# A change to a kernel

A Trainium2 kernel in raw Bass. Each change is traced through the code before it is run; then its result is given, and at the end why.

## The inputs

From the reference program:

~~~python
D_MODEL = 1024
BATCH = 1
SEQ = 512
DEPTH = 1
GRID_W = 64
CTX_LEN = 256
D_FF = 2816
MACARON_WEIGHT = 0.5
S5_WIDTH = 512
S5_GROUP = 16
S5_GROUPS = S5_WIDTH // S5_GROUP
S5_STATE = 64
GLA_HEADS = 4
GLA_DK = 64
GLA_DV = 128
GLA_KEY = GLA_HEADS * GLA_DK
GLA_VAL = GLA_HEADS * GLA_DV
GLA_GATE_RANK = 16
GLA_GATE_NORM = 16.0
GLA_CHUNK = 64
N_DIR = 2
N_BRANCH = 2
N_MOD = 9
RMS_EPS = 1e-6
D_IN = S5_WIDTH + 2 * GLA_KEY + 2 * GLA_VAL + N_DIR * GLA_GATE_RANK + N_BRANCH * D_MODEL
kernel_name = 'hybrid_s5_gla_macaron_dit_layer'
f32 = jnp.float32
~~~

The reference program's inputs, by name, type and shape:

~~~text
x: float32 [1, 512, 1024]
c: float32 [1, 1024]
ctx: float32 [1, 256, 1024]
c_ctx: float32 [1024]
ada_w: float32 [1, 1024, 9216]
ada_b: float32 [1, 9216]
ffn1_norm: float32 [1, 1024]
ffn1_w_gate: float32 [1, 1024, 2816]
ffn1_w_up: float32 [1, 1024, 2816]
ffn1_w_down: float32 [1, 2816, 1024]
mix_norm: float32 [1, 1024]
w_in: float32 [1, 1024, 4128]
s5_lambda_re: float32 [1, 2, 32, 64]
s5_lambda_im: float32 [1, 2, 32, 64]
s5_log_dt: float32 [1, 2, 32]
s5_b_re: float32 [1, 2, 32, 64, 16]
s5_b_im: float32 [1, 2, 32, 64, 16]
s5_c_re: float32 [1, 2, 32, 16, 64]
s5_c_im: float32 [1, 2, 32, 16, 64]
s5_d: float32 [1, 512]
s5_glu_w: float32 [1, 512, 512]
s5_glu_b: float32 [1, 512]
s5_out: float32 [1, 512, 1024]
gla_gate_up: float32 [1, 2, 16, 256]
gla_gate_b: float32 [1, 2, 256]
gla_norm: float32 [1, 512]
gla_out: float32 [1, 512, 1024]
w_o: float32 [1, 1024, 1024]
ffn2_norm: float32 [1, 1024]
ffn2_w_gate: float32 [1, 1024, 2816]
ffn2_w_up: float32 [1, 1024, 2816]
ffn2_w_down: float32 [1, 2816, 1024]
final_norm: float32 [1024]
~~~

## The kernel

This version passes the check below. Parts that the changes do not touch are left out, as marked.

~~~python
from contextlib import ExitStack
import math
import numpy as np
import concourse.bass as bass
from concourse import mybir
F32 = mybir.dt.float32
F32R = mybir.dt.float32r
I32 = mybir.dt.int32
ALU = mybir.AluOpType
ACT = mybir.ActivationFunctionType
AX = mybir.AxisListType
P = 128
D = 1024
KD = D // P
FF = 2816
NL, NC = 512, 256
NT = NL + NC
# ... lines 18 to 22 left out
CH = 8
# ... lines 24 to 27 left out
RANK = 16
# ... lines 29 to 33 left out
SEG = 4
NSEG = FF // P // SEG
TAIL = FF // P - NSEG * SEG
# ... lines 37 to 43 stand in the diff
    for name, count in parts:
        table[name] = n
        n += count
# ... lines 47 to 58 stand in the diff
PI_3 = float(np.float32(TWO_PI - PI_1 - PI_2))
ROUND = 12582912.0
PI_MAX = 3.1415925
def build(nc, a, out):
# ... lines 63 to 69 left out
    def place(name, shape, dt, at=None):
        size = int(np.prod(shape[1:])) * 4
        off = top[0] if at is None else at
        t = nc.alloc_sbuf_tensor_at(name, shape, dt, offset=off)
        if at is None:
            top[0] += (size + 63) // 64 * 64
        assert off + size <= nc.sbuf_usable_end, (name, off + size)
        return t
    KB = 1024
    w_raw = place("w_raw", [P, SLOTS, 1024], F32)
    w_hi = place("w_hi", [P, SLOTS, 1024], F32R)
    w_lo = place("w_lo", [P, SLOTS, 1024], F32R)
    h_at = top[0]
    h_hi = place("h_hi", [P, KD, NT], F32R)
    h_lo = place("h_lo", [P, KD, NT], F32R)
# ... lines 85 to 87 left out
    ones = place("ones", [P, P], F32)
    vecs = place("vecs", [P, P], F32)
    vt = place("vt", [P, P], F32)
    mod = place("mod", [P, NADA, 2], F32)
    amul = place("amul", [P, 3, KD, 2], F32)
    cs = place("cs", [P, KD, 2], F32)
    eps = place("eps", [P, 1], F32)
# ... lines 95 to 104 left out
    act_hi = place("act_hi", [P, SEG, NT], F32R)
    act_lo = place("act_lo", [P, SEG, NT], F32R)
    silu = place("silu", [P, 2, NT], F32)
# ... lines 108 to 114 stand in the diff
        size = int(np.prod(shape[1:])) * 4
        t = place(name, shape, dt, at=m[0])
# ... lines 117 to 126 left out
    glr = mix("glr", [2 * RANK, NT])
# ... lines 128 to 186 left out
    def lat(j):
        return ps[:, 2 * (j % 4), :]
    def ctx_(j):
# ... lines 190 to 205 stand in the diff
        def sem(name):
            return es.enter_context(nc.semaphore(name))
        job_done = sem("job_done")
# ... lines 209 to 218 stand in the diff
        silu_c = sem("silu_c")
        cols_ok = sem("cols_ok")
        act_hi_ok = sem("act_hi_ok")
        act_lo_ok = sem("act_lo_ok")
        sq_ok = sem("sq_ok")
        ssq_ok = sem("ssq_ok")
        rms_ok = sem("rms_ok")
        rstd_ok = sem("rstd_ok")
        xn_ok = sem("xn_ok")
        h_hi_ok = sem("h_hi_ok")
        h_ok = sem("h_ok")
# ... lines 230 to 276 left out
        def wait_read(eng, j):
            if j >= 4:
                eng.wait_ge(slot_read[j % 4], j // 4)
        def was_read(eng, j):
            eng.wait_ge(slot_read[j % 4], j // 4 + 1)
        def is_done(eng, j):
            eng.wait_ge(job_done, j + 1)
        SHIFT, SCALE_, GATE = 0, 1, 2
        @block.sync
        def _(sp):
            def unit(n, src, view):
                s = n % 4 if isinstance(n, int) else None
                sp.wait_ge(w_split, n + 1)
# ... lines 290 to 307 stand in the diff
                wd_src = wd.rearrange("(k p) c -> p k c", p=P)
                def seg(i, tiles):
                    n = first + i * (2 * SEG + 4)
                    for v in range(2 * tiles):
                        s = (first + v) % 4
                        sp.wait_ge(w_split, n + v + 1)
# ... lines 314 to 324 stand in the diff
                        sp.dma_start(raw(s, tiles, 256), wd_src[:, bass.ds(i * SEG, tiles), 256 * v:256 * v + 256])\
                            .then_inc(w_here[s], 16)
                with sp.Fori(0, NSEG) as i:
                    seg(i, SEG)
                seg(NSEG, TAIL)
# ... lines 330 to 337 left out
            sp.wait_ge(xn_ok, 2 * KD)
            sp.dma_start(x_scr, x[:, :, 0:NL]).then_inc(x_spilled, 16)
# ... lines 340 to 369 left out
            for q in range(8):
                n = UNIT["merge"] + q
                c0 = 256 * (q // 2)
# ... lines 373 to 383 left out
            for q in range(8):
                n = UNIT["wo"] + q
                if q == 1:
                    is_done(sp, JOB["merge"] + 15)
                    sp.dma_start(x[:, :, 0:NL], x_scr).then_inc(x_back, 16)
                unit(n, w_o[:, :, P * q:P * q + P], raw(n % 4, KD, P))
            ffn(UNIT["ffn2"], "ffn2", False)
            for t in range(4):
                sp.wait_ge(outc_ok, t + 1)
                sp.dma_start(out[0, P * t:P * t + P, :], out_sb[:, t % 2, :]).then_inc(out_done[t % 2], 16)
            for s in range(2):
                sp.wait_ge(out_done[s], 32)
        @block.gpsimd
        def _(pool):
            pool.sem_inc(w_split, 4)
            pool.memset(ident[:, :], 0.0).then_inc(pool_own, 1)
            pool.memset(ones[:, :], 1.0).then_inc(consts, 1)
            pool.memset(eps[:, :], EPS).then_inc(consts, 1)
            pool.memset(halfpi[:, :], math.pi / 2).then_inc(consts, 1)
# ... lines 403 to 437 stand in the diff
                    pool.memset(tri[:, :, :], 1.0).then_inc(pool_own, 1)
# ... lines 439 to 442 left out
                                       pattern=[[1, P]], channel_multiplier=-1).then_inc(masks_ok, 1)
# ... lines 444 to 457 stand in the diff
                                             stop=(i == len(terms) - 1 and q == 2))
                return last
            def wv(s, k, c):
                return [w[:, s, 0:k * c].rearrange("p (k c) -> p k c", k=k) for w in (w_hi, w_lo)]
# ... lines 462 to 465 left out
            transpose(lat(JOB["vec"])[:, 0:P], vecs[:, :]).then_inc(job_done, 1)
# ... lines 467 to 470 left out
            transpose(lat(j)[:, DG:2 * DG], lam_in[:, 1, :]).then_inc(job_done, 1)
# ... lines 472 to 485 left out
            for b in range(8):
# ... lines 487 to 492 left out
                last.then_inc(job_done, 1)
# ... lines 494 to 497 left out
                for g in range(8):
                    o = (lat if g < 4 else ctx_)(j)[0:GC, P * (g % 4):P * (g % 4) + P]
                    last = pe.matmul(o, bb[:, 8 * b + g, :],
# ... lines 501 to 519 stand in the diff
                norm_count[0] += 1
                wait_read(pe, j)
                for q in range(nb):
                    c = slice(512 * q, min(512 * q + 512, n))
                    last = pe.matmul((lat, ctx_)[q](j)[:, 0:c.stop - c.start], ones[:, :], ssq[:, c],
# ... lines 525 to 542 stand in the diff
                            if two:
                                mv = [(h_hi[:, k, 384 * q:384 * q + 384], h_lo[:, k, 384 * q:384 * q + 384],
                                       (lat, ctx_)[q](j)[:, 0:384]) for q in range(2)]
# ... lines 546 to 566 stand in the diff
                        if v == 0:
                            pe.wait_ge(act_lo_ok, act_base + tiles + i * SEG)
                        wh, wl = wv(s, tiles, 256)
                        for q in range(2):
                            j = js.down(2 * v + q)
                            slot_free(j)
                            terms = []
                            for k in range(tiles):
                                mv = [(act_hi[:, k, 0:NL], act_lo[:, k, 0:NL], lat(j))]
                                if two:
# ... lines 577 to 597 stand in the diff
                    if t == 0:
                        pe.wait_ge(w_split, n + 8)
                    wait_read(pe, j)
                    terms = []
                    for k in range(KD):
                        s = (n + k // 2) % 4
# ... lines 604 to 612 stand in the diff
                    pe.wait_ge(w_split, n + t + 5)
                    wait_read(pe, j)
                    wh, wl = wv((n + t) % 4, KD, c)
                    terms = []
                    for k in range(KD):
                        mv = [(h_hi[:, k, 0:NL], h_lo[:, k, 0:NL], lat(j)[0:c, :])]
                        if toks == NT:
# ... lines 620 to 626 stand in the diff
            tall_jobs(UNIT["q"], JOB["q"], 2, NL)
            for b in range(8):
# ... lines 629 to 636 left out
                last.then_inc(job_done, 1)
# ... lines 638 to 668 left out
            for b in range(8):
# ... lines 670 to 672 left out
                for q in range(4):
                    g = 4 * b + q
                    o = lat(j)[0:LCH, P * q:P * q + P]
                    c0 = NC // CH
# ... lines 677 to 683 left out
            for c in range(4):
# ... lines 685 to 691 left out
                last.then_inc(job_done, 1)
            pe.wait_ge(yl_ok, 4)
            for q in range(2):
                n = UNIT["glu"] + q
                pe.wait_ge(w_split, n + 5)
                wh, wl = wv(n % 4, 4, 256)
                for h in range(2):
                    j = JOB["glu"] + 2 * q + h
# ... lines 700 to 706 stand in the diff
                for d in range(2):
# ... lines 708 to 712 left out
                    last.then_inc(job_done, 1)
# ... lines 714 to 719 left out
                    last.then_inc(job_done, 1)
# ... lines 721 to 762 left out
            for c in range(4):
# ... lines 764 to 767 left out
                last.then_inc(job_done, 1)
            pe.wait_ge(yb_ok, 4)
            pe.wait_ge(yal_ok, 4)
            for q in range(8):
                n = UNIT["merge"] + q
                pe.wait_ge(w_split, n + 5)
                wh, wl = wv(n % 4, 4, 256)
                yh, yl = ((ya_hi, ya_lo), (yb_hi, yb_lo))[q % 2]
                for h in range(2):
                    j = JOB["merge"] + 2 * q + h
# ... lines 778 to 784 stand in the diff
                pe.wait_ge(w_split, n + 5)
                wait_read(pe, j)
# ... lines 787 to 796 stand in the diff
                j = JOB["out"] + t
                wait_read(pe, j)
                for k in range(KD):
                    last = transpose((lat if k < 4 else ctx_)(j)[:, P * (k % 4):P * (k % 4) + P],
                                     x[:, k, P * t:P * t + P])
                last.then_inc(job_done, 1)
        @block.scalar
        def _(act):
            own = [0]
            def link(ins):
                own[0] += 1
                ins.then_inc(act_own, 1)
                act.wait_ge(act_own, own[0])
# ... lines 810 to 837 left out
            for v, row in enumerate((104, 112)):
                ins = act.activation(cs[:, :, v], vt[:, row:row + 8], ACT.Silu)
# ... lines 840 to 843 left out
            for h in range(2):
                j = JOB["ct"] + h
                is_done(act, j)
                act.activation(cm[:, 32 * h:32 * h + 32, :].rearrange("p g c -> p (g c)"), lat(j), ACT.Copy,
                               scale=1.0).then_inc(s5_act, 1)
# ... lines 849 to 858 left out
            for b in range(8):
# ... lines 860 to 863 left out
                act.activation(bt_sb[:, 0, :, :].rearrange("p (h g) c -> p h (g c)", h=2), both(j, 512), ACT.Copy)\
                    .then_inc(slot_read[j % 4], 1)
# ... lines 866 to 875 left out
            def norm(q, j, n):
                for k in range(KD):
# ... lines 878 to 924 stand in the diff
                j = JOB["u"] + s
                is_done(act, j)
                act.activation(u_tok[:, :, s, :], lat(j)[0:NCH, :].rearrange("p (g c) -> p g c", c=GC), ACT.Copy)\
                    .then_inc(slot_read[j % 4], 1)
            act.wait_ge(gla_c, 1)
            for d in range(2):
                act.dma_start(gate_up[RANK * d:RANK * d + RANK, d, :], a["gla_gate_up"][0, d]).then_inc(small_in, 16)
# ... lines 932 to 935 left out
            def evac_tokens(j, dst, n, rows, scale=1.0):
                is_done(act, j)
                ins = act.activation(w_major(dst[:, 0:NL]), row_major(lat(j)[0:rows, :]), ACT.Copy, scale=scale)
                if n == NT:
                    ins = act.activation(dst[:, NL:NT], ctx_(j)[0:rows, 0:NC], ACT.Copy)
# ... lines 941 to 1007 left out
            for ti in range(2):
                for d in range(2):
# ... lines 1010 to 1012 left out
                    dst = g_a[:, :].rearrange("p (b c) -> p b c", b=2)
# ... lines 1014 to 1038 left out
                for t in range(4):
                    is_done(act, j)
                    act.activation(o_sb[:, t, 2 * DV * ti:2 * DV * ti + 2 * DV], lat(j)[:, 0:2 * DV], ACT.Copy)\
                        .then_inc(slot_read[j % 4], 1)
                    was_read(act, j)
                    act.sem_inc(o_ok, 1)
                    j += 1
            act.wait_ge(o_rs, 1)
            act.activation(oms[:, :], oms[:, :], ACT.Sqrt, bias=eps[:, :], scale=1.0 / DV).then_inc(o_rs, 1)
            for c in range(4):
                j = JOB["ybt"] + c
                was_read(act, j)
                act.activation(yb_hi[:, c, :], r_sb[:, c, :], ACT.Copy).then_inc(ybh_ok, 1)
            for t in range(KD):
# ... lines 1053 to 1059 stand in the diff
                is_done(act, j)
                if t >= 2:
                    act.wait_ge(out_done[t % 2], 16)
                act.activation(out_sb[:, t % 2, :].rearrange("p (b c) -> p b c", b=2), both(j, 512), ACT.Copy)\
                    .then_inc(slot_read[j % 4], 1)
                was_read(act, j)
                act.sem_inc(outc_ok, 1)
        @block.vector
        def _(dve):
            own = [0]
            def link(ins):
                own[0] += 1
                ins.then_inc(dve_own, 1)
                dve.wait_ge(dve_own, own[0])
            TT, TS, STT = dve.tensor_tensor, dve.tensor_scalar, dve.scalar_tensor_tensor
# ... lines 1075 to 1142 left out
                dve.sem_inc(slot_read[(JOB["ct"] + h) % 4], 1)
            for b in range(8):
# ... lines 1145 to 1171 left out
                for half in range(2):
                    gh = slice(g0 + 4 * half, g0 + 4 * half + 4)
                    src = (lat, ctx_)[half](j)[0:GC, :].rearrange("p (g t c) -> p g t c", g=4, c=GC)
                    if fwd:
                        ins = dve.tensor_copy(kf[:, gh, 7:15, :], src)
                    else:
                        dve.tensor_copy(kf[:, gh, 0:7, :], src[:, :, 0:7, :])
                        ins = TT(kf[:, gh, 7, :], src[:, :, 7, :], kf[:, gh, 7, :], ALU.add)
                ins.then_inc(slot_read[j % 4], 1)
                was_read(dve, j)
            tmp = ptmp[0:GC, :, :, :].rearrange("p a b c -> p (a b c)")[:, 0:G * GC].rearrange("p (g c) -> p g c", g=G)
# ... lines 1183 to 1207 stand in the diff
                    for k in range(KD):
                        STT(x[:, k, 0:n], x[:, k, 0:n], vt[:, 96 + k:97 + k], rstd[:, 0:n], ALU.mult, ALU.mult)\
                            .then_inc(fin_ok, 1)
                    return
# ... lines 1212 to 1250 stand in the diff
                            dst, sl = (t[:, f_ % 2, :].rearrange("p (b c) -> p b c", b=2) for t in (gu, silu))
# ... lines 1252 to 1267 stand in the diff
                        g = 24 * q + 16 + k
                        ins = STT(x[:, k, 0:NL], lat(j), mod[:, g, 0:1], x[:, k, 0:NL], ALU.mult, ALU.add)
                        if n == NT:
# ... lines 1271 to 1280 stand in the diff
            scale_cols(2, 88)
            norm(1, JOB["norm1"], NT)
            for q in range(4):
                was_read(dve, JOB["xs"] + 12 + q)
            def step(jj, count, first=False):
# ... lines 1286 to 1289 left out
                if not first:
                    dve.wait_ge(scan_step, count)
# ... lines 1292 to 1299 left out
            with dve.Fori(0, 31) as i:
                for q in range(3):
                    jj = i * 3 + (2 + q)
                    count = i * 15 + (5 + 5 * q)
# ... lines 1304 to 1415 left out
            for t in range(KD):
# ... lines 1417 to 1422 left out
                TT(mt[:, t % 2, 0, :], lat(ja), gates[:, t % 2, 0, :], ALU.mult).then_inc(slot_read[ja % 4], 1)
                is_done(dve, jb)
                TT(mt[:, t % 2, 1, :], lat(jb), gates[:, t % 2, 1, :], ALU.mult).then_inc(slot_read[jb % 4], 1)
                was_read(dve, ja)
                was_read(dve, jb)
                TT(mt[:, t % 2, 2, :], mt[:, t % 2, 0, :], mt[:, t % 2, 1, :], ALU.add).then_inc(m32_ok, 1)
                dve.wait_ge(m32_ok, t + 1)
                dve.wait_ge(mh_ok, t + 1)
                TT(m_lo[:, t, :], mt[:, t % 2, 2, :], m_hi[:, t, :].bitcast(F32), ALU.subtract).then_inc(m_ok, 1)
            dve.wait_ge(x_back, 16)
            for k in range(KD):
                j = JOB["wo"] + k
# ... lines 1435 to 1440 stand in the diff
_INS = ['x', 'c', 'ctx', 'c_ctx', 'ada_w', 'ada_b', 'ffn1_norm', 'ffn1_w_gate', 'ffn1_w_up', 'ffn1_w_down', 'mix_norm',
        'w_in', 's5_lambda_re', 's5_lambda_im', 's5_log_dt', 's5_b_re', 's5_b_im', 's5_c_re', 's5_c_im', 's5_d',
# ... lines 1443 to 1459 left out
~~~

## The check

Each version is built for the chip and then run in the instruction-level simulator with its race detector on. The run must end, and the outputs must be finite and agree with the reference within bounds. A version can fail by a data race, a semaphore race, a deadlock, NaN or inf, wrong values, a read of memory that it has not written, or a refusal by the build. The simulator fills memory that was never written with NaN and refuses most reads of bytes that still belong to an earlier tile.

## Change 1, to the kernel above

~~~diff
--- before.py
+++ after.py
@@ -37,7 +37,10 @@
 SLOTS = 4
 FFN_UNITS = NSEG * (2 * SEG + 4) + 2 * TAIL + 4
 FFN_JOBS = NSEG * (2 * SEG + KD) + 2 * TAIL + KD
-ADA_JOBS = 2 * (SEG * NSEG + TAIL)
+ADA_START = 3
+ADA_RING = 4
+JSEG = 2 * SEG + KD
+USEG = 2 * SEG + 4
 UNIT, JOB = {}, {}
 def _number(table, parts):
     n = 0
@@ -47,12 +50,25 @@
     table["end"] = n
 _number(UNIT, [("ffn1", FFN_UNITS), ("u", 4), ("glr", 1), ("k", 2), ("q", 2), ("v", 4), ("r", 4), ("ga", 8),
                ("gb", 8), ("glu", 2), ("merge", 8), ("wo", 8), ("ffn2", FFN_UNITS)])
-_number(JOB, [("vec", 1), ("lam", 1), ("ct", 2), ("x", KD), ("prep", 16), ("ada", 1), ("norm0", 1), ("ffn1", FFN_JOBS + ADA_JOBS),
+_number(JOB, [("vec", 1), ("lam", 1), ("ct", 2), ("x", KD), ("prep", 16), ("ada", ADA_START), ("norm0", 1), ("ffn1", FFN_JOBS),
               ("norm1", 1), ("u", CH), ("glr", 1), ("k", 2), ("q", 2), ("ut", 8), ("xs", 16), ("v", 4), ("vt", 6), ("r", 4),
               ("ga", 8), ("gb", 8), ("y", 8), ("yt", 4), ("glu", 4), ("gla", 32), ("ybt", 4), ("merge", 16),
               ("wo", KD), ("norm2", 1), ("ffn2", FFN_JOBS), ("norm3", 1), ("out", 4)])
 NADA = 9 * KD
-ADA0 = 2 * KD
+def last_user(n):
+    for name in ("glr", "k", "q", "v", "r", "ga", "gb", "wo"):
+        if UNIT[name] <= n < UNIT[name] + {"glr": 1, "k": 2, "q": 2, "v": 4, "r": 4}.get(name, 8):
+            return JOB[name] + n - UNIT[name]
+    for name in ("glu", "merge"):
+        if UNIT[name] <= n < UNIT[name] + {"glu": 2, "merge": 8}[name]:
+            return JOB[name] + 2 * (n - UNIT[name]) + 1
+    if UNIT["u"] <= n < UNIT["u"] + 4:
+        return JOB["u"] + CH - 1
+    for name in ("ffn1", "ffn2"):
+        v = n - UNIT[name] - NSEG * USEG
+        if 0 <= v < 2 * TAIL + 4:
+            return JOB[name] + NSEG * JSEG + (v if v < 2 * TAIL else 2 * TAIL + 2 * (v - 2 * TAIL) + 1)
+    raise ValueError(n)
 TWO_PI = 2 * math.pi
 PI_1 = 6.28125
 PI_2 = float(np.float32(np.round((TWO_PI - PI_1) * 2**20) / 2**20))
@@ -108,7 +124,8 @@
     gu = place("gu", [P, 2, NT], F32)
     ssq = place("ssq", [P, NT], F32)
     rstd = place("rstd", [P, NT], F32)
-    ada_w = place("ada_w", [P, 2, 1024], F32)
+    ada_w = place("ada_w", [P, ADA_RING, D], F32)
+    ada_acc = place("ada_acc", [P, 2, D], F32)
     ffn_end = top[0]
     m = [scratch_at]
     def mix(name, shape, dt=F32):
@@ -190,16 +207,14 @@
         return ps[:, 2 * (j % 4) + 1, :]
     def both(j, n):
         return ps[:, 2 * (j % 4):2 * (j % 4) + 2, 0:n]
-    def ada_cols(j, n):
-        return lat(j)[:, 0:2 * n].rearrange("p (t v) -> p t v", v=2)
+    def ada_cols(j, c0=0):
+        return lat(j)[:, c0:c0 + 2 * KD].rearrange("p (t v) -> p t v", v=2)
+    ADA_COL = 384
     class Seg:
-        def __init__(self, jobs, tiles, ada):
-            self.jobs, self.step = jobs, 2 if ada else 1
-            self.down0 = 2 * tiles * self.step
+        def __init__(self, jobs, tiles):
+            self.jobs, self.down0 = jobs, 2 * tiles
         def gu(self, v):
-            return self.jobs + v * self.step
-        def ada(self, v):
-            return self.jobs + v * self.step + 1
+            return self.jobs + v
         def down(self, k):
             return self.jobs + self.down0 + k
     with ExitStack() as es:
@@ -209,10 +224,9 @@
         slot_read = [sem(f"slot_read{s}") for s in range(4)]
         w_here = [sem(f"w_here{s}") for s in range(4)]
         w_split = sem("w_split")
-        w_used = sem("w_used")
         hi_made = sem("hi_made")
-        ada_here = [sem(f"ada_here{s}") for s in range(2)]
-        ada_used = sem("ada_used")
+        ada_here = [sem(f"ada_here{s}") for s in range(ADA_RING)]
+        acc_ok = sem("acc_ok")
         consts = sem("consts")
         small_in = sem("small_in")
         x_landed = sem("x_landed")
@@ -290,18 +304,20 @@
                 sp.dma_start(view, src).then_inc(w_here[s], 16)
             def raw(s, k, c):
                 return w_raw[:, s, 0:k * c].rearrange("p (k c) -> p k c", k=k)
-            def ada_tile(t, s):
-                sp.wait_ge(ada_used, t + 1)
-                sp.dma_start(ada_w[:, s, :].rearrange("p (k c) -> p k c", k=KD),
-                             a["ada_w"][0].rearrange("(k p) c -> p k c", p=P)[:, :, bass.ds(t * P, P)])\
+            def ada_tile(g, k):
+                s = k % ADA_RING
+                if not isinstance(g, int) or KD * g + k >= ADA_RING:
+                    sp.wait_ge(acc_ok, g * 16 + (2 * (k - ADA_RING) + 2))
+                sp.dma_start(ada_w[:, s, :], a["ada_w"][0][P * k:P * k + P, bass.ds(g * D, D)])\
                     .then_inc(ada_here[s], 16)
             for t in range(4):
                 sp.dma_start(x_in[:, t, :], a["x"][0, P * t:P * t + P, :]).then_inc(x_landed, 16)
             for t in range(2):
                 sp.dma_start(x_in[:, 4 + t, :], a["ctx"][0, P * t:P * t + P, :]).then_inc(x_landed, 16)
+            for g in range(ADA_START):
+                for k in range(KD):
+                    ada_tile(g, k)
             sp.wait_ge(k_out, 16)
-            for t in range(ADA0):
-                ada_tile(t, t % 2)
             def ffn(first, pre, with_ada):
                 wg, wu, wd = (a[f"{pre}_{w}"][0] for w in ("w_gate", "w_up", "w_down"))
                 gu_src = [w.rearrange("(k p) c -> p k c", p=P) for w in (wg, wu)]
@@ -314,11 +330,8 @@
                         sp.dma_start(raw(s, KD, P), gu_src[v % 2][:, :, bass.ds(i * (SEG * P) + (v // 2) * P, P)])\
                             .then_inc(w_here[s], 16)
                         if with_ada:
-                            if tiles == SEG:
-                                ada_tile(i * 8 + (ADA0 + v), v % 2)
-                            else:
-                                for q in range(4):
-                                    ada_tile(ADA0 + 8 * NSEG + 4 * v + q, q % 2)
+                            for k in range(KD * v // (2 * tiles), KD * (v + 1) // (2 * tiles)):
+                                ada_tile(i + ADA_START, k)
                     for v in range(4):
                         s = (first + v) % 4
                         sp.wait_ge(w_split, n + 2 * tiles + v + 1)
@@ -403,35 +416,35 @@
             pool.wait_ge(pool_own, 1)
             pool.affine_select(out=ident[:, :], in_=ident[:, :], compare_op=ALU.not_equal, fill=1.0, base=0,
                                pattern=[[-1, P]], channel_multiplier=1).then_inc(consts, 1)
-            def split(n, s, cols):
-                pool.wait_ge(w_here[s], 16 * ((s_use(n)) + 1))
-                pool.wait_ge(w_used, n + 1)
+            def parts(s, cols, made):
                 pool.tensor_scalar(w_hi[:, s, 0:cols], w_raw[:, s, 0:cols], 1.0, 1.0, ALU.mult, ALU.mult)\
                     .then_inc(hi_made, 1)
-                pool.wait_ge(hi_made, n + 1)
+                pool.wait_ge(hi_made, made)
                 pool.tensor_tensor(w_lo[:, s, 0:cols], w_raw[:, s, 0:cols], w_hi[:, s, 0:cols].bitcast(F32),
                                    ALU.subtract).then_inc(w_split, 1)
-            def s_use(n):
-                return n // 4
-            def ffn(first):
-                with pool.Fori(0, (FFN_UNITS - 4) // 4) as i:
-                    for v in range(4):
-                        s = (first + v) % 4
-                        pool.wait_ge(w_here[s], i * 16 + 16 * ((first + v) // 4 + 1))
-                        pool.wait_ge(w_used, i * 4 + (first + v + 1))
+            def split(n, cols):
+                pool.wait_ge(w_here[n % 4], 16 * (n // 4 + 1))
+                is_done(pool, last_user(n - 4))
+                parts(n % 4, cols, n + 1)
+            def ffn(units, jobs):
+                with pool.Fori(0, NSEG) as i:
+                    for v in range(USEG):
+                        n = units + v
+                        user = jobs + (v - 4 if v >= 4 and v - 4 < 2 * SEG else 2 * SEG + 2 * v + 1 - JSEG)
+                        pool.wait_ge(w_here[n % 4], i * (4 * USEG) + 16 * (n // 4 + 1))
+                        pool.wait_ge(job_done, i * JSEG + (user + 1))
                         pool.sem_inc(slot_taken, 1)
-                        pool.tensor_scalar(w_hi[:, s, :], w_raw[:, s, :], 1.0, 1.0, ALU.mult, ALU.mult)\
-                            .then_inc(hi_made, 1)
-                        pool.wait_ge(hi_made, i * 4 + (first + v + 1))
-                        pool.tensor_tensor(w_lo[:, s, :], w_raw[:, s, :], w_hi[:, s, :].bitcast(F32),
-                                           ALU.subtract).then_inc(w_split, 1)
-                for v in range(FFN_UNITS - 4, FFN_UNITS):
-                    split(first + v, (first + v) % 4, TAIL * 256)
+                        parts(n % 4, 1024, i * USEG + (n + 1))
+                for v in range(2 * TAIL + 4):
+                    n = units + NSEG * USEG + v
+                    pool.wait_ge(w_here[n % 4], 16 * (n // 4 + 1))
+                    is_done(pool, jobs + NSEG * JSEG + (v - 4 if v >= 4 else 2 * v + 1 - KD))
+                    parts(n % 4, 1024 if v < 2 * TAIL else TAIL * 256, n + 1)
             pool.wait_ge(k_out, 16)
-            ffn(UNIT["ffn1"])
+            ffn(UNIT["ffn1"], JOB["ffn1"])
             n = UNIT["u"]
             while n < UNIT["ffn2"]:
-                split(n, n % 4, 8 * 2 * RANK if n == UNIT["glr"] else 1024)
+                split(n, 8 * 2 * RANK if n == UNIT["glr"] else 1024)
                 if n == UNIT["u"] + 3:
                     pool.wait_ge(h_ok, 2 * KD)
                     pool.memset(zmask[:, :], 1.0).then_inc(pool_own, 1)
@@ -444,14 +457,15 @@
                     pool.affine_select(out=tri[:, 1, :], in_=tri[:, 1, :], compare_op=ALU.is_ge, fill=0.0, base=0,
                                        pattern=[[-1, P]], channel_multiplier=1).then_inc(masks_ok, 1)
                 n += 1
-            ffn(UNIT["ffn2"])
+            is_done(pool, JOB["wo"] + 5)
+            ffn(UNIT["ffn2"], JOB["ffn2"])
         @block.tensor
         def _(pe):
-            pe.sem_inc(w_used, 4)
-            pe.sem_inc(ada_used, 2)
-            def split_mm(terms, check=True):
+            def split_mm(terms, k_wait=None):
                 last = None
                 for i, (sh, sl, moving) in enumerate(terms):
+                    if k_wait is not None:
+                        pe.wait_ge(h_ok, k_wait + i + 1)
                     for q, (st, part) in enumerate(((sl, 0), (sh, 1), (sh, 0))):
                         for mv in moving:
                             last = pe.matmul(mv[2], st, mv[part], start=(i == 0 and q == 0),
@@ -501,19 +515,17 @@
                                      cp[:, b % 2, g, lag0:lag0 + 8, :].rearrange("p s c -> p (s c)"),
                                      start=True, stop=True)
                 last.then_inc(job_done, 1)
-            def ada_tile(o, s, here):
-                pe.wait_ge(ada_here[s], here)
-                for k in range(KD):
-                    last = pe.matmul(o, ada_w[:, s, P * k:P * k + P], cs[:, k, :],
-                                     start=(k == 0), stop=(k == KD - 1))
-                last.then_inc(ada_used, 1)
-            pe.wait_ge(silu_c, 1)
-            j = JOB["ada"]
-            wait_read(pe, j)
-            for t in range(ADA0):
-                ada_tile(ada_cols(j, ADA0)[:, t, :], t % 2, 16 * (t // 2 + 1))
-            pe.wait_ge(ada_used, 2 + ADA0)
-            pe.sem_inc(job_done, 1)
+            def ada_sums(cols):
+                for t in range(KD):
+                    for v in range(2):
+                        last = pe.matmul(cols[:, t, v:v + 1], ada_acc[:, v, P * t:P * t + P], ones[:, 0:1],
+                                         start=True, stop=True)
+                return last
+            for g in range(ADA_START):
+                j = JOB["ada"] + g
+                pe.wait_ge(acc_ok, 16 * (g + 1))
+                wait_read(pe, j)
+                ada_sums(ada_cols(j)).then_inc(job_done, 1)
             def norm_sum(j, n):
                 nb = 1 if n == NL else 2
                 pe.wait_ge(ssq_ok, norm_count[0] * KD + KD)
@@ -525,18 +537,20 @@
                                      start=True, stop=True)
                 last.then_inc(job_done, 1)
             norm_count = [0]
-            def ffn(units, jobs, n, h_value, with_ada, act_base):
+            def ffn(units, jobs, n, norms, act_base):
                 two = n == NT
                 def seg(i, tiles):
-                    un = units + i * (2 * SEG + 4)
-                    js = Seg(jobs, tiles, with_ada)
-                    jseg = (2 * SEG * js.step + KD)
+                    un = units + i * USEG
+                    js = Seg(jobs, tiles)
                     def slot_free(j):
-                        pe.wait_ge(slot_read[j % 4], j // 4 + i * (jseg // 4))
+                        pe.wait_ge(slot_read[j % 4], j // 4 + i * (JSEG // 4))
                     for v in range(2 * tiles):
                         s, j = (units + v) % 4, js.gu(v)
                         pe.wait_ge(w_split, un + (v + 5))
                         slot_free(j)
+                        if two and v == 2 * tiles - 1:
+                            pe.wait_ge(acc_ok, i * 16 + 16 * (ADA_START + 1))
+                            ada_sums(ada_cols(j, ADA_COL))
                         wh, wl = wv(s, KD, P)
                         terms = []
                         for k in range(KD):
@@ -546,21 +560,7 @@
                             else:
                                 mv = [(h_hi[:, k, 0:NL], h_lo[:, k, 0:NL], lat(j))]
                             terms.append((wh[:, k, :], wl[:, k, :], mv))
-                        split_mm(terms).then_inc(job_done, 1)
-                        pe.wait_ge(job_done, (j + 1) + i * jseg)
-                        pe.sem_inc(w_used, 1)
-                        if with_ada:
-                            j = js.ada(v)
-                            slot_free(j)
-                            if tiles == SEG:
-                                ada_tile(ada_cols(j, 1)[:, 0, :], v % 2, i * 64 + 16 * ((ADA0 + v) // 2 + 1))
-                            else:
-                                for q in range(4):
-                                    t = ADA0 + 8 * NSEG + 4 * v + q
-                                    ada_tile(ada_cols(j, 4)[:, q, :], q % 2, 16 * (t // 2 + 1))
-                            done = (2 + ADA0 + v + 1 + i * 8) if tiles == SEG else 2 + ADA0 + 8 * NSEG + 4 * v + 4
-                            pe.wait_ge(ada_used, done)
-                            pe.sem_inc(job_done, 1)
+                        split_mm(terms, KD * norms if v == 0 else None).then_inc(job_done, 1)
                     for v in range(4):
                         s = (units + 2 * tiles + v) % 4
                         pe.wait_ge(w_split, un + (2 * tiles + v + 5))
@@ -577,21 +577,14 @@
                                     mv.append((act_hi[:, k, NL:NT], act_lo[:, k, NL:NT], ctx_(j)[:, 0:NC]))
                                 terms.append((wh[:, k, P * q:P * q + P], wl[:, k, P * q:P * q + P], mv))
                             split_mm(terms).then_inc(job_done, 1)
-                        pe.wait_ge(job_done, (j + 1) + i * jseg)
-                        pe.sem_inc(w_used, 1)
                 with pe.Fori(0, NSEG) as i:
                     seg(i, SEG)
                 seg(NSEG, TAIL)
             norm_sum(JOB["norm0"], NT)
-            pe.wait_ge(h_ok, KD)
-            ffn(UNIT["ffn1"], JOB["ffn1"], NT, None, True, 0)
+            ffn(UNIT["ffn1"], JOB["ffn1"], NT, 0, 0)
             norm_sum(JOB["norm1"], NT)
-            pe.wait_ge(h_ok, 2 * KD)
             def hview(t, k, cols):
                 return t[:, k, :][:, cols]
-            def used(n, j):
-                is_done(pe, j)
-                pe.sem_inc(w_used, 1)
             def wide_jobs(n, j0, count, cols, rows):
                 for t in range(count):
                     j = j0 + t
@@ -604,9 +597,7 @@
                         mv = [(w_hi[:, s, 512 * (k % 2):512 * (k % 2) + 512], w_lo[:, s, 512 * (k % 2):512 * (k % 2) + 512],
                                lat(j)[0:rows, :])]
                         terms.append((cols(h_hi, k, t), cols(h_lo, k, t), mv))
-                    split_mm(terms).then_inc(job_done, 1)
-                is_done(pe, j0 + count - 1)
-                pe.sem_inc(w_used, 4)
+                    split_mm(terms, KD if t == 0 else None).then_inc(job_done, 1)
             def tall_jobs(n, j0, count, toks, c=P):
                 for t in range(count):
                     j = j0 + t
@@ -620,7 +611,6 @@
                             mv.append((h_hi[:, k, NL:NT], h_lo[:, k, NL:NT], ctx_(j)[0:c, 0:NC]))
                         terms.append((wh[:, k, :], wl[:, k, :], mv))
                     split_mm(terms).then_inc(job_done, 1)
-                    used(n + t, j)
             wide_jobs(UNIT["u"], JOB["u"], CH, lambda h, k, t: h[:, k, t:NT:CH], NCH)
             tall_jobs(UNIT["glr"], JOB["glr"], 1, NT, 2 * RANK)
             tall_jobs(UNIT["k"], JOB["k"], 2, NT)
@@ -700,7 +690,6 @@
                     wait_read(pe, j)
                     split_mm([(wh[:, k, P * h:P * h + P], wl[:, k, P * h:P * h + P],
                                [(y_hi[:, k, :], y_lo[:, k, :], lat(j))]) for k in range(4)]).then_inc(job_done, 1)
-                used(n, j)
             pe.wait_ge(small_in, 16 * 22)
             j = JOB["gla"]
             for ti in range(2):
@@ -778,7 +767,6 @@
                     wait_read(pe, j)
                     split_mm([(wh[:, k, P * h:P * h + P], wl[:, k, P * h:P * h + P],
                                [(yh[:, k, :], yl[:, k, :], lat(j))]) for k in range(4)]).then_inc(job_done, 1)
-                used(n, j)
             pe.wait_ge(m_ok, KD)
             for q in range(KD):
                 n, j = UNIT["wo"] + q, JOB["wo"] + q
@@ -787,10 +775,8 @@
                 wh, wl = wv(n % 4, KD, P)
                 split_mm([(wh[:, k, :], wl[:, k, :], [(m_hi[:, k, :], m_lo[:, k, :], lat(j))])
                           for k in range(KD)]).then_inc(job_done, 1)
-                used(n, j)
             norm_sum(JOB["norm2"], NL)
-            pe.wait_ge(h_ok, 3 * KD)
-            ffn(UNIT["ffn2"], JOB["ffn2"], NL, None, False, FF // P)
+            ffn(UNIT["ffn2"], JOB["ffn2"], NL, 2, FF // P)
             norm_sum(JOB["norm3"], NL)
             pe.wait_ge(fin_ok, KD)
             for t in range(4):
@@ -878,47 +864,42 @@
                     if q == 0:
                         was_read(act, JOB["x"] + k)
                     else:
-                        was_read(act, (JOB["ffn1"] + FFN_JOBS + ADA_JOBS - KD, JOB["wo"], JOB["ffn2"] + FFN_JOBS - KD)[q - 1] + k)
+                        was_read(act, (JOB["ffn1"] + FFN_JOBS - KD, JOB["wo"], JOB["ffn2"] + FFN_JOBS - KD)[q - 1] + k)
                     if k >= 2 or q:
                         act.wait_ge(ssq_ok, KD * q + k - 1)
                     act.activation(silu[:, k % 2, 0:n], x[:, k, 0:n], ACT.Square).then_inc(sq_ok, 1)
                 is_done(act, j)
+                ins = act.activation(rstd[:, 0:NL], lat(j), ACT.Sqrt, bias=eps[:, :], scale=1.0 / D)
                 if n == NT:
-                    act.activation(rstd[:, 0:NL], lat(j), ACT.Sqrt, bias=eps[:, :], scale=1.0 / D)
-                    act.activation(rstd[:, NL:NT], ctx_(j)[:, 0:NC], ACT.Sqrt, bias=eps[:, :], scale=1.0 / D)\
-                        .then_inc(slot_read[j % 4], 1)
-                else:
-                    act.activation(rstd[:, 0:NL], lat(j), ACT.Sqrt, bias=eps[:, :], scale=1.0 / D)\
-                        .then_inc(slot_read[j % 4], 1)
+                    ins = act.activation(rstd[:, NL:NT], ctx_(j)[:, 0:NC], ACT.Sqrt, bias=eps[:, :], scale=1.0 / D)
+                ins.then_inc(slot_read[j % 4], 1)
                 if q == 3:
                     return
+                act.wait_ge(cols_ok, q + 1)
                 for k in range(KD):
                     act.wait_ge(xn_ok, KD * q + k + 1)
                     parts = [(slice(0, NL), 0)] + ([(slice(NL, NT), 1)] if n == NT else [])
                     for c, v in parts:
                         ins = act.activation(h_hi[:, k, c], gu[:, k % 2, c], ACT.Identity,
-                                             bias=mod[:, 24 * q + k, v:v + 1], scale=amul[:, q, k, v:v + 1])
+                                             bias=mod[:, 24 * q + k, v:v + 1])
                     ins.then_inc(h_hi_ok, 1)
-            def ffn(jobs, n, ada):
+            def ffn(jobs, n):
                 def seg(i, tiles):
-                    js = Seg(jobs, tiles, ada)
-                    jseg = 2 * SEG * js.step + KD
+                    js = Seg(jobs, tiles)
                     for f in range(tiles):
                         jg, ju = js.gu(2 * f), js.gu(2 * f + 1)
                         dst, src = silu[:, f % 2, 0:n], lat(jg)
                         if n == NT:
                             dst, src = dst.rearrange("p (b c) -> p b c", b=2), both(jg, 384)
-                        act.wait_ge(job_done, (jg + 1) + i * jseg)
+                        act.wait_ge(job_done, (jg + 1) + i * JSEG)
                         act.activation(dst, src, ACT.Silu).then_inc(slot_read[jg % 4], 1)
-                        act.wait_ge(slot_read[ju % 4], (ju // 4 + 1) + i * (jseg // 4))
+                        act.wait_ge(slot_read[ju % 4], (ju // 4 + 1) + i * (JSEG // 4))
                         act.activation(act_hi[:, f, 0:n], gu[:, f % 2, 0:n], ACT.Copy).then_inc(act_hi_ok, 1)
                 with act.Fori(0, NSEG) as i:
                     seg(i, SEG)
                 seg(NSEG, TAIL)
-            act.wait_ge(cols_ok, 1)
             norm(0, JOB["norm0"], NT)
-            ffn(JOB["ffn1"], NT, True)
-            act.wait_ge(cols_ok, 2)
+            ffn(JOB["ffn1"], NT)
             norm(1, JOB["norm1"], NT)
             act.wait_ge(h_ok, 2 * KD)
             for s in range(CH):
@@ -1053,7 +1034,7 @@
                 act.wait_ge(m32_ok, t + 1)
                 act.activation(m_hi[:, t, :], mt[:, t % 2, 2, :], ACT.Copy).then_inc(mh_ok, 1)
             norm(2, JOB["norm2"], NL)
-            ffn(JOB["ffn2"], NL, False)
+            ffn(JOB["ffn2"], NL)
             norm(3, JOB["norm3"], NL)
             for t in range(4):
                 j = JOB["out"] + t
@@ -1183,25 +1164,43 @@
             link(TT(tmp, dg5[:, :].unsqueeze(2).to_broadcast([GC, G, GC]),
                     ident[0:GC, 0:GC].unsqueeze(1).to_broadcast([GC, G, GC]), ALU.mult))
             TT(kf[:, :, 7, :], kf[:, :, 7, :], tmp, ALU.add).then_inc(k_ok, 1)
-            def ada_batch(j, dst, nt, b_cols):
-                TT(dst, ada_cols(j, nt), b_cols.unsqueeze(2).to_broadcast([P, nt, 2]), ALU.add)\
-                    .then_inc(slot_read[j % 4], 1)
+            def ada_add(g, k):
+                s = k % ADA_RING
+                dve.wait_ge(ada_here[s], g * (16 * KD // ADA_RING) + 16 * (k // ADA_RING + 1))
+                for v in range(2):
+                    if k == 0:
+                        TS(ada_acc[:, v, :], ada_w[:, s, :], cs[:, k, v:v + 1], None, ALU.mult).then_inc(acc_ok, 1)
+                    else:
+                        dve.wait_ge(acc_ok, g * 16 + (2 * k + v - 1))
+                        STT(ada_acc[:, v, :], ada_w[:, s, :], cs[:, k, v:v + 1], ada_acc[:, v, :],
+                            ALU.mult, ALU.add).then_inc(acc_ok, 1)
+            def ada_bias(cols, t):
+                return TT(mod[:, t, :], cols, vt[:, t].unsqueeze(2).to_broadcast([P, KD, 2]), ALU.add)
             def scale_cols(q, g_row):
                 STT(amul[:, q, :, :], mod[:, 24 * q + 8:24 * q + 16, :], 1.0,
                     vt[:, g_row:g_row + 8].unsqueeze(2).to_broadcast([P, 8, 2]), ALU.add, ALU.mult).then_inc(cols_ok, 1)
             dve.wait_ge(silu_c, 1)
-            is_done(dve, JOB["ada"])
-            ada_batch(JOB["ada"], mod[:, 0:ADA0, :], ADA0, vt[:, 0:ADA0])
-            was_read(dve, JOB["ada"])
+            for g in range(ADA_START):
+                if g:
+                    is_done(dve, JOB["ada"] + g - 1)
+                for k in range(KD):
+                    ada_add(g, k)
+                if g:
+                    ada_bias(ada_cols(JOB["ada"] + g - 1), slice(KD * (g - 1), KD * g))\
+                        .then_inc(slot_read[(JOB["ada"] + g - 1) % 4], 1)
+            j = JOB["ada"] + ADA_START - 1
+            is_done(dve, j)
+            ada_bias(ada_cols(j), slice(KD * (ADA_START - 1), KD * ADA_START)).then_inc(slot_read[j % 4], 1)
+            was_read(dve, j)
             scale_cols(0, 72)
+            def add_square(q, k, n):
+                dve.wait_ge(sq_ok, KD * q + k + 1)
+                if k == 0:
+                    dve.tensor_copy(ssq[:, 0:n], silu[:, 0, 0:n]).then_inc(ssq_ok, 1)
+                else:
+                    dve.wait_ge(ssq_ok, KD * q + k)
+                    TT(ssq[:, 0:n], ssq[:, 0:n], silu[:, k % 2, 0:n], ALU.add).then_inc(ssq_ok, 1)
             def norm(q, j, n):
-                for k in range(KD):
-                    dve.wait_ge(sq_ok, KD * q + k + 1)
-                    if k == 0:
-                        dve.tensor_copy(ssq[:, 0:n], silu[:, 0, 0:n]).then_inc(ssq_ok, 1)
-                    else:
-                        dve.wait_ge(ssq_ok, KD * q + k)
-                        TT(ssq[:, 0:n], ssq[:, 0:n], silu[:, k % 2, 0:n], ALU.add).then_inc(ssq_ok, 1)
                 was_read(dve, j)
                 link(dve.reciprocal(rstd[:, 0:n], rstd[:, 0:n]))
                 if q == 3:
@@ -1212,39 +1211,33 @@
                 parts = [(slice(0, NL), 0)] + ([(slice(NL, NT), 1)] if n == NT else [])
                 def xn(k):
                     if k >= 2:
-                        dve.wait_ge(h_hi_ok, KD * q + k - 1)
-                    TT(gu[:, k % 2, 0:n], x[:, k, 0:n], rstd[:, 0:n], ALU.mult).then_inc(xn_ok, 1)
+                        dve.wait_ge(h_ok, KD * q + k - 1)
+                    for c, v in parts:
+                        ins = STT(gu[:, k % 2, c], x[:, k, c], amul[:, q, k, v:v + 1], rstd[:, c], ALU.mult, ALU.mult)
+                    ins.then_inc(xn_ok, 1)
+                xn(0)
                 for k in range(KD):
-                    xn(k)
+                    if k + 1 < KD:
+                        xn(k + 1)
                     dve.wait_ge(xn_ok, KD * q + k + 1)
+                    dve.wait_ge(h_hi_ok, KD * q + k + 1)
                     for c, v in parts:
-                        ins = TS(silu[:, k % 2, c], gu[:, k % 2, c], amul[:, q, k, v:v + 1],
-                                 mod[:, 24 * q + k, v:v + 1], ALU.mult, ALU.add)
-                    link(ins)
-                    dve.wait_ge(h_hi_ok, KD * q + k + 1)
-                    TT(h_lo[:, k, 0:n], silu[:, k % 2, 0:n], h_hi[:, k, 0:n].bitcast(F32), ALU.subtract)\
-                        .then_inc(h_ok, 1)
+                        ins = STT(h_lo[:, k, c], gu[:, k % 2, c], mod[:, 24 * q + k, v:v + 1],
+                                  h_hi[:, k, c].bitcast(F32), ALU.add, ALU.subtract)
+                    ins.then_inc(h_ok, 1)
             def ffn(jobs, n, q, act_base):
                 def seg(i, tiles):
-                    js = Seg(jobs, tiles, q == 0)
-                    jseg = 2 * SEG * js.step + KD
+                    js = Seg(jobs, tiles)
                     def done(j):
-                        dve.wait_ge(job_done, (j + 1) + i * jseg)
+                        dve.wait_ge(job_done, (j + 1) + i * JSEG)
                     def read(j):
-                        dve.wait_ge(slot_read[j % 4], (j // 4 + 1) + i * (jseg // 4))
-                    def modulation(v):
-                        j = js.ada(v)
-                        done(j)
-                        if tiles == SEG:
-                            t = bass.ds(i * 8 + (ADA0 + v), 1)
-                            ada_batch(j, mod[:, t, :], 1, vt[:, t])
-                        else:
-                            t = ADA0 + 8 * NSEG + 4 * v
-                            ada_batch(j, mod[:, t:t + 4, :], 4, vt[:, t:t + 4])
+                        dve.wait_ge(slot_read[j % 4], (j // 4 + 1) + i * (JSEG // 4))
+                    ada = ((0, 3), (3, 6), (6, 8), (8, 8)) if tiles == SEG else ((0, 5), (5, 8))
                     for f_ in range(tiles):
                         jg, ju = js.gu(2 * f_), js.gu(2 * f_ + 1)
                         if q == 0:
-                            modulation(2 * f_)
+                            for k in range(*ada[f_]):
+                                ada_add(i + ADA_START, k)
                         read(jg)
                         done(ju)
                         if n == NT:
@@ -1252,16 +1245,13 @@
                             src = both(ju, 384)
                         else:
                             dst, src, sl = gu[:, f_ % 2, 0:n], lat(ju), silu[:, f_ % 2, 0:n]
+                        if q == 0 and f_ == tiles - 1:
+                            ada_bias(ada_cols(ju, ADA_COL), bass.ds(i * KD + KD * ADA_START, KD))
                         STT(dst, src, 0.5, sl, ALU.mult, ALU.mult).then_inc(slot_read[ju % 4], 1)
                         read(ju)
                         dve.wait_ge(act_hi_ok, (act_base + f_ + 1) + i * SEG)
                         TT(act_lo[:, f_, 0:n], gu[:, f_ % 2, 0:n], act_hi[:, f_, 0:n].bitcast(F32), ALU.subtract)\
                             .then_inc(act_lo_ok, 1)
-                        if q == 0:
-                            modulation(2 * f_ + 1)
-                    if q == 0:
-                        for v in range(2 * tiles - 2, 2 * tiles):
-                            read(js.ada(v))
                     for k in range(KD):
                         j = js.down(k)
                         done(j)
@@ -1271,10 +1261,16 @@
                             ins = STT(x[:, k, NL:NT], ctx_(j)[:, 0:NC], mod[:, g, 1:2], x[:, k, NL:NT],
                                       ALU.mult, ALU.add)
                         ins.then_inc(slot_read[j % 4], 1)
+                        if tiles == TAIL and k:
+                            add_square(q + 1, k - 1, n)
+                    if tiles == TAIL:
+                        add_square(q + 1, KD - 1, n)
                     read(js.down(KD - 1))
                 with dve.Fori(0, NSEG) as i:
                     seg(i, SEG)
                 seg(NSEG, TAIL)
+            for k in range(KD):
+                add_square(0, k, NT)
             norm(0, JOB["norm0"], NT)
             ffn(JOB["ffn1"], NT, 0, 0)
             scale_cols(1, 80)
@@ -1435,6 +1431,9 @@
                 is_done(dve, j)
                 STT(x[:, k, 0:NL], lat(j), mod[:, 40 + k, 0:1], x[:, k, 0:NL], ALU.mult, ALU.add)\
                     .then_inc(slot_read[j % 4], 1)
+                if k:
+                    add_square(2, k - 1, NL)
+            add_square(2, KD - 1, NL)
             norm(2, JOB["norm2"], NL)
             ffn(JOB["ffn2"], NL, 2, FF // P)
             norm(3, JOB["norm3"], NL)
~~~

### Trace

1. Hunks in order.
 - Constants: `ADA_JOBS`, `ADA0` go; `ADA_START=3`, `ADA_RING=4`, `JSEG=16`, `USEG=12`, `last_user` come; "ada" has 3 jobs, ffn1 has 92.
 - SBUF: `ada_w` doubles, `ada_acc` is new.
 - `Seg` loses the ada jobs; `w_used`, `ada_used` go, `acc_ok` comes, `ada_here` has four.
 - sync: modulation tiles become [128,1024] rows, the first 24 ahead of the `k_out` wait.
 - gpsimd: splits wait on `job_done`.
 - tensor: `ada_sums`, a `h_ok` wait per k, self-waits removed.
 - scalar: the norm drops `scale`, one `cols_ok` wait moves.
 - vector: `ada_add`, `ada_bias`, `add_square` placed earlier, norm rewritten.

2. Numbers: NSEG=5, TAIL=2, FFN_UNITS=68, FFN_JOBS=5*16+4+8=92. Jobs: vec 0, lam 1, ct 2-3, x 4-11, prep 12-27, ada 28-30, norm0 31, ffn1 32-123, norm1 124. JSEG is divisible by 4, so `j // 4 + i * (JSEG // 4)` keeps the slot. USEG/4=3 uses per trip gives 48 on `w_here`, which is `4 * USEG`.

3. Does the ring of weights hold? Tile (g,k) waits `acc_ok >= 16g+2(k-4)+2`. For g=1,k=0 that is 10, the second increment of (0,4), the earlier user of slot 0. For g=8,k=7 it is 136, both increments of (8,3). `ada_here` waits g*32+16 or +32, two uses per group. Each load of a slot follows consumption of its predecessor, so two DMAs never share a semaphore in flight.

4. Accumulator chain: `acc_ok >= g*16+2k+v-1`. The write (k-1,v) is number 16g+2(k-1)+v+1, the same. So each read-after-write on the vector engine has its semaphore. For k=0 the old sum must have been used: at the start `is_done(dve, JOB["ada"]+g-1)`; in the loop all jobs of the preceding segment were awaited.

5. Do the tiles arrive without a cycle? Vector takes k 0-2, 3-5, 6-7 at f=0,1,2. Sync issues tile v after weight unit v. Tile 5 needs `w_split >= n+6`, so unit n+1 is split, whose slot was used by the preceding segment's down unit 1, already finished. Tile 7 needs unit n+3 split, whose slot was used by the preceding last down unit, finished too; it also needs tile 3 consumed, at f=1. Tensor blocks only at v=7 for 16*(i+4). Tail: k 0-4 then 5-7, sync issuing two per v; tile 4 needs tile 0 and `w_split >= n+3`; the final wait is 144=9*16. No cycle.

6. `ada_sums` writes columns 384..399 of the `ju` bank, then `split_mm` starts at columns 0..383 in that bank. Does `start` destroy the sums? The Trainium skill's PSUM page says the flag clears bits, not data; nothing accumulates in these columns afterwards. `slot_free(j)` precedes both, and `done(ju)` precedes `ada_bias`. That read comes before the STT on the same engine that signals `slot_read`. Operands: lhsT [128,128], moving `ones[:, 0:1]`, output [128,1], fp32, valid. The result is the sum over partitions of w*cs, and row 128k+p meets `cs[p,k]`, so the product is right.

7. Coverage of mod: start groups 0-2 give shift, scale, gate of ffn1. Groups 3..7 come in the loop, 8 in the tail, at `ds(8i+24, 8)`, ending at 72. `scale_cols(1)` needs group 4 and `scale_cols(2)` group 7, both after ffn1. Scalar waits `cols_ok >= q+1`, with three increments for q=0,1,2.

8. Splits against users. v=0..3 in the loop wait for user jobs-7,-5,-3,-1. For i>0 these are the last jobs of the preceding down units. For ffn1 at i=0 they ask for at most 32 jobs, norm0 included; norm0 needs no weights. For ffn2 at i=0, unit 0 replaces wo unit 4 = jobs-5, yet the wait gives jobs-7: a fault? `is_done(pool, JOB["wo"] + 5)` covers units 0 and 1; v=2 waits wo+6 and v=3 waits norm2, past wo+7. v>=4 waits jobs+v-4. Tail: v<4 gives 2v+1-8, v>=4 gives v-4, right.

9. `last_user`: unit 68 asks for 64: v=4, job ffn1+80+4+1, the first tail down unit's second job. Units u map to u+7, as `wide_jobs` reads all four slots. The calls for v, r, ga and gb are left out; four jobs for v over 768 tokens fit one tall job per unit. glu and merge use 2(n)+1, their two halves. Waiters on `slot_taken`, if any, are not printed.

10. Norm: `xn(k+1)` waits `h_ok >= 8q+k`, the h_lo of k-1, the former user of that `gu` half, which also implies scalar read it. h_hi = gu+mod, h_lo = (gu+mod)-h_hi, with amul folded into gu: values agree. Tensor waits `h_ok >= KD*norms + k+1` on the first job, with norms 0, 1, 2; the eighth term covers all later jobs.

11. Squares: scalar's square k waits `ssq_ok >= 8q+k-1` and the read of down job k. Vector runs add k-1 after STT k, needing only square k-1, which needs add k-3. Progress holds. Counts 8,16,24,32 match `norm_sum`. Each `x` slice is final, since `slot_read` sits on the last STT.

12. Memory reuse. In wo, `ssq` is now written while later wo jobs read `m_hi`/`m_lo`; earlier it came after all wo jobs. `silu` was already written there. Whether `ssq` shares bytes with `m_hi` depends on unprinted placements. Likewise the first four `ada_w` tiles, and `ada_acc`, are written before `k_out`; the prep buffers' addresses are left out. These stay open.

13. Space grows 8+8=16 KiB. Printed parts: 48 weights, 48 h, 66 in the ffn scratch, plus x at about 24 and small ones: near 190 of about 208 KiB. What is placed after `ffn_end` is not printed, so the total cannot be formed. `TS(..., None, ALU.mult)` omits op1; an ordinary one-op form.

14. PSUM slots: ada jobs each signal `slot_read` once, norm0 once from scalar. Later jobs move slots, and printed users compute `j % 4`.

15. Weighing: no printed line breaks an order or value. The riskiest new access is the early load of `ada_w` and the early write of `ssq` over bytes possibly shared, which no printed line closes; among the printed ones it is the ffn2 slot reuse, closed by `is_done(pool, JOB["wo"] + 5)`. The forecast is a pass, with a data race from overlap as the main alternative.

Verdict before the run: it passes the check (chance of passing: 76 in 100).

### Result

The version passed the check.

## Why change 1 passed

A near version deadlocked:

~~~text
DeadlockException: Deadlock detected!
simulate(): machine quiescent with 43 timeline(s) still parked — deadlock:
  core 0 I-2650: parked on SemWait { wait: SyncWait { sync_type: semaphore, id: 103, ant_name: Some("slot_read2"), wait_mode: sem_ge_imm, wait_value: Some(30), wait_reg: None }, receive_overhead_ns: 29 }
  core 0 I-2668: parked on Devi
~~~

From that version to this one:

~~~diff
--- before.py
+++ after.py
@@ -876,4 +876,5 @@
                 if q == 3:
                     return
+                act.wait_ge(cols_ok, q + 1)
                 for k in range(KD):
                     act.wait_ge(xn_ok, KD * q + k + 1)
@@ -898,8 +899,6 @@
                     seg(i, SEG)
                 seg(NSEG, TAIL)
-            act.wait_ge(cols_ok, 1)
             norm(0, JOB["norm0"], NT)
             ffn(JOB["ffn1"], NT)
-            act.wait_ge(cols_ok, 2)
             norm(1, JOB["norm1"], NT)
             act.wait_ge(h_ok, 2 * KD)
~~~

The easiest place to break was the handshake between the scalar and vector engines at the end of ffn1. In the tail segment vector now runs `add_square(q + 1, k - 1, n)` between the down jobs, and each waits `sq_ok`, raised by scalar's squares in `norm(1, ...)`. Vector reaches `scale_cols(1, 80)`, which raises `cols_ok` to 2, only after that ffn. Scalar must therefore start its squares before it waits for `cols_ok`. The line `act.wait_ge(cols_ok, q + 1)` stands after the squares and the `rstd` activations, just ahead of the first use of `mod`.

The near version kept `act.wait_ge(cols_ok, 2)` before `norm(1, ...)`. Vector then stops in the first `add_square` after tail down jobs 116 and 117, waiting for `sq_ok` 9, and job 118 is never read. Tensor's job 122, in slot 2, waits `slot_read[j % 4]` for 42 // 4 + 5*4 = 30. That fits the printed `slot_read2` with value 30; the message names no engine, so this instruction is likely the one parked, since scalar's read wait for job 118, which has the same value, stands behind `act.wait_ge(cols_ok, 2)` and is never reached. The rule is the code's own semaphore order: a cyclic wait never ends. In the kernel before the change the early wait was harmless, because vector took the squares inside `norm`, after `scale_cols`.

The trace in hindsight. The forecast was right, but the decisive cycle was never traced. Step 7 notes `cols_ok >= q+1` and that the scale columns come after ffn1. Step 11 concludes "Progress holds" from `ssq_ok` and the down reads alone, without placing the `cols_ok` wait after the squares; the conclusion is true, its support incomplete.

Step 1 is false in "one `cols_ok` wait moves": two waits, for 1 and 2, are removed, and one inside `norm` replaces them, which also adds a wait for 3.

Steps 9, 12 and 13 rested on left-out calls, placements and sizes. The pass settles them for the checker: the build found space, and no race from shared bytes was reported. It settles nothing about the chip. The near version's order on a chip is not run.

To carry over. When work that waits on another engine is moved ahead of the instruction that raises a semaphore, check that the other engine does not wait for that semaphore before producing what the moved work needs.
